# A change to a kernel

A Trainium2 kernel in raw Bass. Each change is traced through the code before it is run; then its result is given, and at the end why.

## The inputs

From the reference program:

~~~python
D_MODEL = 1024
BATCH = 1
SEQ = 1024
DEPTH = 2
GRID_W = 64
CTX_LEN = 256
D_MIX = D_MODEL
HEAD_DIM = 64
A_WIDTH = D_MIX // 2
A_HEADS = A_WIDTH // HEAD_DIM
A_KV_HEADS = A_HEADS // 4
A_GROUP = A_HEADS // A_KV_HEADS
B_WIDTH = D_MIX // 4
B_GROUPS = B_WIDTH // HEAD_DIM
CHUNK = 128
C_WIDTH = D_MIX // 4
C_HEADS = C_WIDTH // HEAD_DIM
C_QK_DIM = HEAD_DIM // 2
D_FF = 256 * ((8 * D_MODEL // 3 + 255) // 256)
CONV_W = 3
Q_BLOCK = 128
ROPE_THETA = 10000.0
EPS = 1e-6
N_MOD = 6
IN_SIZES = (A_WIDTH, A_KV_HEADS * HEAD_DIM, A_KV_HEADS * HEAD_DIM,
            B_WIDTH, B_WIDTH,
            C_WIDTH, C_WIDTH, C_WIDTH)
IN_SPLITS = tuple(int(s) for s in np.cumsum(IN_SIZES)[:-1])
D_IN = int(sum(IN_SIZES))
kernel_name = "hybrid_headgroup_dit_block"
_drawn_inputs = setup_inputs
def setup_inputs(seed: int = 0) -> dict:
    key = jax.random.key(seed)
    ks = jax.random.split(key, 26)
    nrm = lambda k, shp: jax.random.normal(k, shp, jnp.float32)
    L, D = DEPTH, D_MODEL
    return {
        "x": nrm(ks[0], (BATCH, SEQ, D)),
        "c": nrm(ks[1], (BATCH, D)),
        "ctx": nrm(ks[2], (BATCH, CTX_LEN, D)),
        "c_ctx": nrm(ks[3], (D,)),
        "w_mod": nrm(ks[4], (L, D, N_MOD * D)) * (0.5 * D ** -0.5),
        "b_mod": nrm(ks[5], (L, N_MOD * D)) * 0.01,
        "g_pre_mix": 1.0 + 0.02 * nrm(ks[6], (L, D)),
        "g_post_mix": 1.0 + 0.02 * nrm(ks[7], (L, D)),
        "w_in": nrm(ks[8], (L, D, D_IN)) * D ** -0.5,
        "gq_a": 1.0 + 0.02 * nrm(ks[9], (L, HEAD_DIM)),
        "gk_a": 1.0 + 0.02 * nrm(ks[10], (L, HEAD_DIM)),
        "gv_b": 1.0 + 0.02 * nrm(ks[11], (L, B_WIDTH)),
        "w_s": nrm(ks[12], (L, B_GROUPS, CHUNK, CHUNK)) * CHUNK ** -0.5,
        "b_s": nrm(ks[13], (L, B_GROUPS, CHUNK)) * 0.02,
        "lam_q1": nrm(ks[14], (L, C_QK_DIM)) * 0.1,
        "lam_k1": nrm(ks[15], (L, C_QK_DIM)) * 0.1,
        "lam_q2": nrm(ks[16], (L, C_QK_DIM)) * 0.1,
        "lam_k2": nrm(ks[17], (L, C_QK_DIM)) * 0.1,
        "g_sub_c": 1.0 + 0.02 * nrm(ks[18], (L, HEAD_DIM)),
        "w_out": nrm(ks[19], (L, D_MIX, D)) * D_MIX ** -0.5,
        "g_pre_ffn": 1.0 + 0.02 * nrm(ks[20], (L, D)),
        "g_post_ffn": 1.0 + 0.02 * nrm(ks[21], (L, D)),
        "w_up": nrm(ks[22], (L, D, 2 * D_FF)) * D ** -0.5,
        "w_conv": nrm(ks[23], (L, CONV_W, 2 * D_FF)) * CONV_W ** -0.5,
        "b_conv": nrm(ks[24], (L, 2 * D_FF)) * 0.02,
        "w_down": nrm(ks[25], (L, D_FF, D)) * D_FF ** -0.5,
    }
def setup_inputs(seed=0):
    import zlib
    import numpy as np
    out = dict(_drawn_inputs(seed))
    spreads = {}
    factors = {'g_pre_mix': 6.336,
     'g_post_mix': 6.464,
     'gq_a': 8.0,
     'gk_a': 8.0,
     'gv_b': 8.0,
     'b_s': 8.0,
     'lam_q1': 8.0,
     'lam_k1': 6.3,
     'lam_q2': 5.409,
     'lam_k2': 3.505,
     'g_sub_c': 55.915,
     'g_pre_ffn': 5.271,
     'g_post_ffn': 7.007,
     'b_conv': 5.467}
    for name, (base, spread) in spreads.items():
        noise = np.random.default_rng([zlib.crc32(name.encode()), seed]).standard_normal(out[name].shape)
        drawn = base * np.exp(spread * noise) if base else spread * noise
        out[name] = __import__('jax').numpy.asarray(drawn.astype(out[name].dtype))
    for name, factor in factors.items():
        out[name] = (out[name] * factor).astype(out[name].dtype)
    return out
~~~

## The kernel

This version passes the check below. Parts that the changes do not touch are left out, as marked.

~~~python
from contextlib import ExitStack
import numpy as np
import concourse.bass as bass
from concourse import mybir
F32 = mybir.dt.float32
F32R = mybir.dt.float32r
ALU = mybir.AluOpType
ACT = mybir.ActivationFunctionType
AX = mybir.AxisListType.X
P = 128
DEPTH = 2
D = 1024
SEQ = 1024
CTX_LEN = 256
GRID_W = 64
HD = 64
AH = 8
# ... lines 18 to 20 left out
CH = 4
CD = HD // 2
DFF = 2816
D_IN = 2048
N_MOD = 6
EPS = 1e-6
ROPE_THETA = 10000.0
KD = D // P
CT = CTX_LEN // P
NT = (CTX_LEN + SEQ) // P
# ... lines 31 to 33 left out
SHIFT_MIX, SCALE_MIX, GATE_MIX, SHIFT_FFN, SCALE_FFN, GATE_FFN = range(N_MOD)
LAM_INIT = [0.8 - 0.6 * float(np.exp(-0.3 * l)) for l in range(DEPTH)]
KV_COLS = [(1536, 2048, 0), (512, 768, 512)]
KV_N = 768
# ... lines 38 to 52 left out
QW_AT = 49056
QW_END = 143360
Y_AT = 151456
# ... lines 56 to 61 left out
    for width, at in ((HD, 0), (CD, HD)):
# ... lines 63 to 71 left out
def skewed(e, n, stages, ahead):
    last = max(lag for lag, _ in stages)
    assert ahead % 2 == 0 and n % 2 == 0 and ahead >= last
    for s in range(ahead):
        for lag, stage in stages:
# ... lines 77 to 83 left out
        for lag, stage in stages:
# ... lines 85 to 94 left out
class Phase:
    def __init__(self, nc, name):
        self.nc, self.name, self.ctx, self.sems = nc, name, ExitStack(), []
# ... lines 98 to 104 left out
    def sb(self, name, shape, dt=F32):
        return self.ctx.enter_context(self.nc.sbuf_tensor(f"{self.name}_{name}", shape, dt))
# ... lines 107 to 112 left out
    def within(self, arena):
        at, end = arena[0], arena[0] + arena[1]
        def place(name, shape, dt=F32):
            nonlocal at
            tile = self.nc.alloc_sbuf_tensor_at(f"{self.name}_{name}", shape, dt, offset=at)
            at += 4 * int(np.prod(shape[1:]))
            assert at <= end
            return tile
        return place
    def ps(self, name, shape, dt=F32):
        return self.ctx.enter_context(self.nc.psum_tensor(f"{self.name}_{name}", shape, dt))
    def sem(self, name):
        self.sems.append(self.nc.alloc_semaphore(f"{self.name}_{name}"))
        return self.sems[-1]
class SplitLoad:
    RING = 4
    def __init__(self, ph, dram, cols, n):
        self.dram, self.cols, self.n = dram.rearrange("(k p) c -> k p c", p=P), cols, n
        self.raw = ph.sb("w_raw", [P, self.RING, n])
        self.hi, self.lo = ph.sb("w_hi", [P, KD, n], F32R), ph.sb("w_lo", [P, KD, n], F32R)
        self.loaded = [ph.sem(f"w_loaded{i}") for i in range(self.RING)]
        self.hi_done, self.lo_done = ph.sem("w_hi_done"), ph.sem("w_lo_done")
    def sync(self, e):
        for k in range(KD):
            slot = k % self.RING
            if k >= self.RING:
                e.wait_ge(self.lo_done, k - self.RING + 1)
            for a, b, at in self.cols:
                e.dma_start(self.raw[:, slot, at:at + b - a], self.dram[k, :, a:b]).then_inc(self.loaded[slot], 16)
    def scalar(self, e):
        for k in range(KD):
            slot = k % self.RING
            e.wait_ge(self.loaded[slot], 16 * len(self.cols) * (k // self.RING + 1))
            e.copy(self.hi[:, k, :], self.raw[:, slot, :]).then_inc(self.hi_done, 1)
    def vector(self, e):
        for k in range(KD):
            e.wait_ge(self.hi_done, k + 1)
            e.tensor_tensor(self.lo[:, k, :], self.raw[:, k % self.RING, :], self.hi[:, k, :], ALU.subtract).then_inc(self.lo_done, 1)
    def ready(self, e, k):
        e.wait_ge(self.lo_done, k + 1)
class NormTurn:
    def __init__(self, ph, c, which, hT_d, t0):
        self.c, self.which, self.hT_d, self.t0 = c, which, hT_d, t0
        self.xn = ph.sb("xn", [P, 2, D])
        self.ss, self.ms, self.rs = (ph.sb(f"nt_{n}", [P, 2]) for n in ("ss", "ms", "rs"))
        self.tp = ph.ps("hT_turn", [P, KD, P])
        self.hf = ph.sb("hf", [P, 2, KD, P])
        self.hs = ph.sb("hs", [P, 2, 2, KD, P], F32R)
        self.ss_done, self.ms_done, self.rs_done = (ph.sem(f"nt_{n}") for n in ("ss_done", "ms_done", "rs_done"))
        self.xn_done = ph.sem("nt_xn_done")
        self.turned = ph.sem("nt_turned")
        self.mod_done = ph.sem("nt_mod_done")
        self.hi_done = ph.sem("nt_hi_done")
        self.lo_done = ph.sem("nt_lo_done")
        self.stored = [ph.sem("hT_stored0"), ph.sem("hT_stored1")]
# ... lines 168 to 218 left out
class Setup:
    def __init__(self, ph, l, c, inp, bank=None):
        self.l, self.c, self.inp = l, c, inp
# ... lines 222 to 229 left out
        for at, src in ((V_GMIX, inp["g_pre_mix"][l].rearrange("(r f) -> r f", f=P)),
                        (V_GFFN, inp["g_pre_ffn"][l].rearrange("(r f) -> r f", f=P)),
                        (V_TAP, inp["w_conv"][l].rearrange("w (r f) -> (w r) f", f=P)),
                        (V_BCONV, inp["b_conv"][l].rearrange("(r f) -> r f", f=P)),
                        (V_BS, inp["b_s"][l])):
# ... lines 235 to 244 left out
        l, c, inp = self.l, self.c, self.inp
        e.wait_ge(self.zeroed, 1)
        for at, n, src in self.pieces:
# ... lines 248 to 285 left out
class Modulation:
# ... lines 287 to 289 left out
    def __init__(self, ph, cs, inp, mod_d, groups, ring, accs, one_bank=False):
        self.one_bank = one_bank
        self.cs, self.mod_d, self.groups, self.ring, self.accs = cs, mod_d, groups, ring, accs
        self.sel, self.bias = ph.sb("m_sel", [P, 24, 32]), ph.sb("m_bias", [P, self.CW])
        self.zeroed, self.bias_in, self.sel_done = (ph.sem(f"m_{m}") for m in ("zeroed", "bias_in", "sel_done"))
        self.b_v = inp["b_mod"].rearrange("l (r c) -> (l r) c", c=self.CW)
        self.wm = ph.sb("m_wm", [P, ring, self.GRP, self.CW])
        self.rows = ph.sb("m_rows", [P, 2, self.CW])
        self.acc = ph.ps("m_acc", [P, accs, self.CW])
        self.turn = self.acc[:, 0, :].rearrange("p (b f) -> p b f", f=P) if one_bank else ph.ps("m_turn", [P, 4, P])[:, :, :]
        self.w_in = [ph.sem(f"m_w_in{i}") for i in range(ring)]
        self.w_used, self.rows_done, self.turned, self.ab_done = (ph.sem(f"m_{m}") for m in ("w_used", "rows_done", "turned", "ab_done"))
        self.stored = {gi: ph.sem(f"m_stored{gi}") for gi, (_, g) in enumerate(groups) if any(kind == "gate" for kind, _, _ in self.USES[g])}
        self.w_v = inp["w_mod"].rearrange("l (k p) (g j c) -> l g k p j c", p=P, g=self.NG, j=self.GRP)
        self.chunks = KD * len(groups)
        self.abs = [sum(2 for kind, _, _ in self.USES[g] if kind != "gate") for _, g in groups]
# ... lines 306 to 450 left out
class QueryLoads:
    HEAD = 4
    def __init__(self, nc, ph, l, c, x_of, w_in, tiles):
        self.c, self.x_of, self.tiles, self.w_v = c, x_of, tiles, w_in.rearrange("(k p) c -> p k c", p=P)
        place = QW_AT
        def at(name, shape, dt=F32, keep=False):
            nonlocal place
            tile = nc.alloc_sbuf_tensor_at(f"qw{l}_{name}", shape, dt, offset=place)
            if not keep:
                place += -(-4 * int(np.prod(shape[1:])) // 32) * 32
            assert place <= QW_END
            return tile
        self.x = at("x", [P, 2, D])
        self.ss, self.ms, self.rs = (at(f"n_{m}", [P, 2]) for m in ("ss", "ms", "rs"))
        self.w_raw = at("w_raw", [P, KD, Q_N], keep=True)
        self.w_lo, self.w_hi = at("w_lo", [P, KD, Q_N], F32R), at("w_hi", [P, KD, Q_N], F32R)
        self.sqj = at("sqj", [P, D])
        self.x_stored = ph.sem(f"qw{l}_x_stored")
        self.x_in, self.w_loaded = [ph.sem(f"qw{l}_x_in{i}") for i in range(2)], [ph.sem(f"qw{l}_w_loaded{i}") for i in range(KD // 2)]
        self.w_hi_done, self.w_lo_done = ph.sem(f"qw{l}_w_hi_done"), ph.sem(f"qw{l}_w_lo_done")
        self.ss_done, self.stat_done, self.xn_done = ph.sem(f"qw{l}_ss_done"), ph.sem(f"qw{l}_stat_done"), ph.sem(f"qw{l}_xn_done")
# ... lines 472 to 474 left out
        for a, b, at in Q_COLS:
# ... lines 476 to 496 left out
    def split_lo(self, e, k):
        e.wait_ge(self.w_hi_done, k + 1)
        e.tensor_tensor(self.w_lo[:, k, :], self.w_raw[:, k, :], self.w_hi[:, k, :], ALU.subtract).then_inc(self.w_lo_done, 1)
def front_phase(nc, l, c, ql, hT_d, q_d, y_d, rope_in, tiles, n_queries, ahead, kl):
    N, NQ = len(tiles), n_queries
    with Phase(nc, f"fr{l}") as ph:
# ... lines 503 to 506 left out
        raw = ph.sb("raw", [P, 2, AH * HD + 2 * CH * CD])
# ... lines 508 to 517 left out
        hp = ph.ps("hT_turn", [P, KD, P])
# ... lines 519 to 521 left out
        h_turned, mod_done, hi_done, lo_done = (ph.sem(m) for m in ("h_turned", "mod_done", "hi_done", "lo_done"))
# ... lines 523 to 582 left out
        def _(e):
            def hi(i, h):
# ... lines 585 to 759 left out
        def _(e):
# ... lines 761 to 768 left out
            def lo(i, h):
                u, ks = i % 2, slice(4 * h, 4 * h + 4)
# ... lines 771 to 863 left out
class KeyLoads:
    def __init__(self, nc, ph, w_in, hT_d, order):
        self.w_raw, self.w_lo = ph.pair("w_raw", "w_lo", [P, KD, KV_N])
        self.w_hi = nc.alloc_sbuf_tensor_at(f"{ph.name}_w_hi", [P, KD, KV_N], F32R, offset=KVW_AT)
        self.hs = nc.alloc_sbuf_tensor_at(f"{ph.name}_hs", [P, 2, 2, KD, P], F32R, offset=KVH_AT)
        self.w_v, self.hT_d, self.order = w_in.rearrange("(k p) c -> p k c", p=P), hT_d, order
        self.loaded, self.h_in = ph.sem("kvw_loaded"), [ph.sem("h_in0"), ph.sem("h_in1")]
        self.w_hi_done, self.w_lo_done = ph.sem("w_hi_done"), ph.sem("w_lo_done")
    def first(self, e):
        for a, b, at in KV_COLS:
# ... lines 874 to 879 left out
    def split_lo(self, e, k):
        e.wait_ge(self.w_hi_done, k + 1)
        e.tensor_tensor(self.w_lo[:, k, :], self.w_raw[:, k, :], self.w_hi[:, k, :], ALU.subtract).then_inc(self.w_lo_done, 1)
def kv_phase(nc, l, c, kl, hT_d, rope_in, fq, mod_of, setup_of, gk_in):
    N = NT
# ... lines 885 to 892 left out
    with Phase(nc, f"kv{l}") as ph:
# ... lines 894 to 896 left out
        ph.sb("place", [P, (KVH_END - ph.next_place()) // 4])
        assert ph.next_place() == KVH_END
        kv = ph.ps("kv", [P, 2, 1024])
        raw = ph.sb("raw", [P, 2, KV_N])
# ... lines 901 to 911 left out
        mm_done = ph.sem("mm_done")
# ... lines 913 to 1045 left out
        def _(e):
            def post_k(r):
# ... lines 1048 to 1075 left out
                e.tensor_tensor(stC[:, :, 1], kcr[:, u].unsqueeze(2).broadcast_to(wide), stC[:, :, 0], ALU.subtract).then_inc(post, 1)
# ... lines 1077 to 1091 left out
class FirstQueries:
    def __init__(self, nc, ph, l, stage, q_d, block):
        self.c_at = ph.next_place()
        self.quA = nc.alloc_sbuf_tensor_at(f"al{l}_quA", [P, 2, 8, P], F32R, offset=stage[0])
        self.quC = nc.alloc_sbuf_tensor_at(f"al{l}_quC", [P, 2, 8, P], F32R, offset=self.c_at)
        self.q_d, self.block = q_d, block
        self.qA_in, self.qC_in = [ph.sem(f"qA_in{i}") for i in range(2)], [ph.sem(f"qC_in{i}") for i in range(2)]
    def load_a(self, e, u):
        e.dma_start(self.quA[:, u].bitcast(F32), self.q_d[self.block, u]).then_inc(self.qA_in[u], 16)
    def load_c(self, e, u):
        e.dma_start(self.quC[:, u].bitcast(F32), self.q_d[self.block, 2 + u]).then_inc(self.qC_in[u], 16)
def attention_phase(nc, l, c, b0, KEYS, q_d, y_d, stage, fq, ahead):
    blocks, NK = len(KEYS), TOK
    STEPS, UNIT = 16, 8
    NS, NC, NU = STEPS * blocks, STEPS * blocks // 2, STEPS * blocks // 4
    HEAD = [0, 1, 4, 5, 2, 3, 6, 7]
    END = NS + 10
    HEADK, MID, MAIN_C = 1024, 256, 1536
    assert NK == HEADK + MID and MAIN_C == NK + MID
    WHOLE = {0: (0, 3), 1: (3, 6), 2: (6, NT)}
# ... lines 1112 to 1126 left out
        at, done = {}, 0
# ... lines 1128 to 1138 left out
    for n in range(END):
# ... lines 1140 to 1144 left out
        turns += [("TA", n - 1, 2)] if 0 <= n - 1 < NS and 2 in groups_a(n - 1) else []
        turns += [("TC", key_c(n), 2)] if key_c(n) is not None and 2 in groups_c(key_c(n)) else []
        turns += [("OC", unit_at(n, O_C), 0)] if unit_at(n, O_C) is not None else []
    turn_of = {what: at for at, what in enumerate(turns)}
    BANKS = 3
# ... lines 1150 to 1155 stand in the diff
        quA, quC, qA_in, qC_in = fq.quA, fq.quC, fq.qA_in, fq.qC_in
        yA, yC = st("yA", [P, 2, AH * HD]), st("yC", [P, 2, 4, HD])
        oTA, oTC = st("oTA", [P, 2, P]), st("oTC", [P, P])
        oc, sq = st("oc", [P, 4, HD]), st("sq", [P, 4, HD])
        prA, prC = ph.sb("prA", [P, 4, NK]), ph.sb("prC", [P, 3, NK])
# ... lines 1161 to 1169 left out
        maxA, maxC = ph.sem("maxA"), ph.sem("maxC")
# ... lines 1171 to 1239 left out
        def _(e):
# ... lines 1241 to 1326 left out
            for n in range(END):
# ... lines 1328 to 1358 left out
                    turn_a(n - 1, 2)
                if 2 in by_c:
# ... lines 1361 to 1366 stand in the diff
                e.wait_ge(sA_done, n + 1)
                if n >= 4:
                    e.wait_ge(tA_done, turnsA[n - 4])
                w = keys_of(n) * P
                e.tensor_scalar(prA[:, n % 4, 0:w], S[:, 0:w], -1.0, None, ALU.mult, ALU.min, nmA[:, n % 4:n % 4 + 1]).then_inc(maxA, 1)
            def max_c(n):
# ... lines 1373 to 1380 left out
                e.tensor_scalar(dst, S[:, at:at + w], -1.0, None, ALU.mult, ALU.min, nmC[:, n % 6:n % 6 + 1]).then_inc(maxC, 1)
# ... lines 1382 to 1442 left out
            for n in range(END):
# ... lines 1444 to 1462 left out
                if n < NS:
                    max_c(n)
                if unit_at(n, O_C) is not None:
                    finish_c(unit_at(n, O_C))
                if 0 <= n - 1 < NS:
# ... lines 1468 to 1474 stand in the diff
            def combine(k):
                unit, j, w = k // 2 % 4, k % 2, keys_of(2 * k) * P
# ... lines 1477 to 1497 left out
            for n in range(END):
                if octet_at(n, 15) is not None:
# ... lines 1500 to 1505 stand in the diff
                u = n // 4
                e.wait_ge(maxA, n + 1)
# ... lines 1508 to 1512 left out
            def exp_c(n):
                k, sub, u = n // 2, n % 2, n // 4
                e.wait_ge(maxC, n + 1)
# ... lines 1516 to 1522 left out
            def pa_out(n, g):
# ... lines 1524 to 1528 left out
                e.copy(ptA[:, ka:kb, pair % 3, n % 2, :], bank("TA", n, g)[:, 0:kb - ka, :]).then_inc(outA_act, 1)
            def pc_out(k):
# ... lines 1531 to 1535 left out
                e.copy(ptC[:, ka:kb, u % 2, k % 2, :], bank("TC", k, 0)[:, 0:kb - ka, :]).then_inc(outC_act, 1)
            def oT_a(u):
# ... lines 1538 to 1540 left out
                e.copy(oTA[:, :, :], bank("PVA", u, 0)[:, 0:2]).then_inc(oTA_done, 1)
            def oT_c(u):
# ... lines 1543 to 1545 left out
                e.copy(oTC[:, :], bank("PVC", u, 0)[:, 0]).then_inc(oTC_done, 1)
            for n in range(END):
# ... lines 1548 to 1555 left out
                if unit_at(n, PV_C) is not None:
                    oT_c(unit_at(n, PV_C))
                if n < NS:
# ... lines 1559 to 1565 stand in the diff
        self.y = nc.alloc_sbuf_tensor_at(f"wo{l}_y", [P, 2, D], F32, offset=Y_AT)
        self.y_in = [ph.sem(f"wo{l}_y_in{u}") for u in range(2)]
        self.raw = nc.alloc_sbuf_tensor_at(f"wo{l}_w_raw", [P, KD, D], F32, offset=WO_AT)
        self.lo = nc.alloc_sbuf_tensor_at(f"wo{l}_w_lo", [P, KD, D], F32R, offset=WO_AT)
        self.hi = nc.alloc_sbuf_tensor_at(f"wo{l}_w_hi", [P, KD, D], F32R, offset=WO_AT + 4 * KD * D)
# ... lines 1571 to 1576 stand in the diff
        for i in range(KD // 2):
            e.dma_start(self.raw[:, 2 * i:2 * i + 2, :], self.w_v[:, 2 * i:2 * i + 2, :]).then_inc(self.loaded[i], 16)
    def split_hi(self, e, k):
        e.wait_ge(self.loaded[k // 2], 16)
        e.copy(self.hi[:, k, :], self.raw[:, k, :]).then_inc(self.hi_done, 1)
# ... lines 1582 to 1592 stand in the diff
        self.raw = nc.alloc_sbuf_tensor_at(f"up{l}_u_raw", [P, 2, KD, P], F32, offset=U_AT)
        self.hi = nc.alloc_sbuf_tensor_at(f"up{l}_u_hi", [P, 2, KD, P], F32R, offset=U_AT + 8 * KD * P)
        self.lo = nc.alloc_sbuf_tensor_at(f"up{l}_u_lo", [P, 2, KD, P], F32R, offset=U_AT + 16 * KD * P)
        self.loaded, self.hi_done = [ph.sem(f"up{l}_in{s}") for s in range(2)], ph.sem(f"up{l}_hi_done")
        self.up_v = inp["w_up"][l].rearrange("(k p) (s c) -> p k s c", p=P, s=2)
    def first(self, e):
        for s in range(2):
            e.dma_start(self.raw[:, s], self.up_v[:, :, s, 0:P]).then_inc(self.loaded[s], 16)
    def split_hi(self, e, s):
        e.wait_ge(self.loaded[s], 16)
        e.copy(self.hi[:, s], self.raw[:, s]).then_inc(self.hi_done, 1)
    def split_lo(self, e, s):
        e.wait_ge(self.hi_done, s + 1)
        e.tensor_tensor(self.lo[:, s], self.raw[:, s], self.hi[:, s], ALU.subtract)
def gates(ph, inp, mod_d, l, which_gate, g_name, G, g):
# ... lines 1608 to 1613 left out
    def vector(e):
        e.wait_ge(g_in, 48)
        for v in range(2):
            e.tensor_tensor(G[:, v, :], G[:, v, :], g[:, :], ALU.mult).then_inc(g_done, 1)
        e.wait_ge(g_done, 2)
    return sync, vector
def mix_out_phase(nc, l, c, t0, inp, mod_d, y_d, x_of, xs_d, hT, wo, up, hv=None):
    N, LAG = NT - t0, 2
    HALF = N // 2
    with Phase(nc, f"mo{l}") as ph:
        w_hi, w_lo = wo.hi, wo.lo
        hf = ph.sb("hf", [P, KD, P])
        G = ph.sb("G", [P, 2, D])
        gates_sync, gates_vector = gates(ph, inp, mod_d, l, GATE_MIX, "g_post_mix", G, hf[:, :, :].rearrange("p k f -> p (k f)"))
        x, xn = ph.sb("x", [P, 2, D]), ph.sb("xn", [P, 2, D])
        ys = ph.sb("ys", [P, 2, 2, KD, P], F32R)
        assert ph.next_place() == Y_AT
        ph.sb("y_place", [P, 2, D])
        y, y_in = wo.y, wo.y_in
        yT, op, hp = ph.ps("yT", [P, KD, P]), ph.ps("op", [P, 2, D]), ph.ps("hT_turn", [P, KD, P])
        sso, mso, rso, ssx, msx, rsx = (ph.sb(m, [P, 2]) for m in ("sso", "mso", "rso", "ssx", "msx", "rsx"))
        x_in, x_stored = ([ph.sem(f"{m}{u}") for u in range(2)] for m in ("x_in", "x_stored"))
        assert ph.next_place() <= WO_AT
        y_turned, ys_hi, ys_lo, mm_done = (ph.sem(m) for m in ("y_turned", "ys_hi", "ys_lo", "mm_done"))
        sqo_done, sto_done, tn_done, sum_done = (ph.sem(m) for m in ("sqo_done", "sto_done", "tn_done", "sum_done"))
        sqx_done, stx_done, xn_done = (ph.sem(m) for m in ("sqx_done", "stx_done", "xn_done"))
        diff_done, x_hi, x_lo = ph.sem("diff_done"), ph.sem("x_hi"), ph.sem("x_lo")
        h_turned, mod_done, hi_done, lo_done = (ph.sem(m) for m in ("h_turned", "mod_done", "hi_done", "lo_done"))
# ... lines 1642 to 1645 left out
        def _(e):
            def load_y(i):
                if i >= 2:
                    e.wait_ge(y_turned, 2 * (i - 2) + 2)
                e.dma_start(y[:, i % 2, :], y_d[i + t0]).then_inc(y_in[i % 2], 16)
            def load_x(i):
# ... lines 1652 to 1654 left out
                e.dma_start(x[:, i % 2, :], x_of(i + t0)).then_inc(x_in[i % 2], 16)
            def store(i):
                e.wait_ge(sum_done, i + 1)
                e.dma_start(xs_d[i + t0], x[:, i % 2, :]).then_inc(x_stored[i % 2], 16)
# ... lines 1659 to 1680 left out
        def _(e):
            def y_hi(i, h):
                e.wait_ge(y_turned, 2 * i + h + 1)
                if i >= 2 and h == 0:
                    e.wait_ge(mm_done, i - 1)
                e.copy(ys[:, i % 2, 0, 4 * h:4 * h + 4, :], yT[:, 4 * h:4 * h + 4, :]).then_inc(ys_hi, 1)
            def square_o(i):
                u = i % 2
                e.wait_ge(mm_done, i + 1)
                if i >= 2:
                    e.wait_ge(h_turned, 2 * (i - 2) + 2)
                e.activation(xn[:, u, :], op[:, u, :], ACT.Square, scale=D ** -0.5, accum_out=sso[:, u:u + 1]).then_inc(sqo_done, 1)
            def square_x(i):
                u = i % 2
                e.wait_ge(sum_done, i + 1)
                e.activation(xn[:, u, :], x[:, u, :], ACT.Square, scale=D ** -0.5, accum_out=ssx[:, u:u + 1]).then_inc(sqx_done, 1)
# ... lines 1697 to 1701 left out
            def hi(i, h):
                e.wait_ge(mod_done, KD * i + 4 * h + 4)
                e.copy(hT[:, 0, 4 * h:4 * h + 4, i * P:(i + 1) * P], hf[:, 4 * h:4 * h + 4, :]).then_inc(hi_done, 1)
            def first_hi(i, h):
                e.wait_ge(mod_done, KD * i + 4 * h + 4)
                e.copy(hv.hi[1 + h][:, :, i * P:(i + 1) * P], hv.raw[:, 4 * h:4 * h + 4, i * P:(i + 1) * P]).then_inc(x_hi, 1)
            def second_hi(i):
# ... lines 1709 to 1716 stand in the diff
                if i + 1 < N:
                    y_hi(i + 1, 0)
                if 0 <= i - 1 < N:
                    square_x(i - 1)
                if 0 <= i - LAG < N and hv is None:
# ... lines 1722 to 1768 left out
        def _(e):
            def turn_y(i, h):
                if h == 0:
                    e.wait_ge(y_in[i % 2], 16 * (i // 2) + 16)
                if i:
                    e.wait_ge(ys_lo, 2 * (i - 1) + h + 1)
                for k in range(4 * h, 4 * h + 4):
                    ins = e.transpose(yT[:, k, :], y[:, i % 2, k * P:(k + 1) * P], c.ident[:, :])
                ins.then_inc(y_turned, 1)
# ... lines 1778 to 1785 left out
            def project(i, q):
                u, a = i % 2, 512 * (q // 2)
                if q == 0 and i >= 2:
                    e.wait_ge(tn_done, i - 1)
# ... lines 1790 to 1804 stand in the diff
                    if q % 2 == 0 and i + 1 < N:
                        turn_y(i + 1, q // 2)
                    if q % 2 == 1 and 0 <= i - LAG < N:
                        turn_h(i - LAG, q // 2)
        @block.vector
        def _(e):
            def y_lo(i, h):
                ks = slice(4 * h, 4 * h + 4)
                e.wait_ge(ys_hi, 2 * i + h + 1)
                e.tensor_tensor(ys[:, i % 2, 1, ks, :], yT[:, ks, :], ys[:, i % 2, 0, ks, :], ALU.subtract).then_inc(ys_lo, 1)
# ... lines 1815 to 1822 left out
            def modulate(i, h):
                v = stream(i)
                e.wait_ge(h_turned, 2 * i + h + 1)
                if i and hv is None:
                    e.wait_ge(lo_done, 2 * (i - 1) + h + 1)
# ... lines 1828 to 1830 left out
            def lo(i, h):
                ks, at = slice(4 * h, 4 * h + 4), slice(i * P, (i + 1) * P)
                e.wait_ge(hi_done, 2 * i + h + 1)
                e.tensor_tensor(hT[:, 1, ks, at], hf[:, ks, :], hT[:, 0, ks, at], ALU.subtract).then_inc(lo_done, 1)
            def first_lo(i, h):
                at = slice(i * P, (i + 1) * P)
                e.wait_ge(x_hi, 2 * i + h + 1)
                e.tensor_tensor(hv.lo[1 + h][:, :, at], hv.raw[:, 4 * h:4 * h + 4, at], hv.hi[1 + h][:, :, at],
                                ALU.subtract).then_inc(x_lo, 1)
            def second_lo(i):
# ... lines 1841 to 1851 stand in the diff
                    y_lo(i + 1, 0)
                for h in range(2):
                    if h and i + 1 < N:
                        y_lo(i + 1, 1)
                    if 0 <= i - LAG < N:
# ... lines 1857 to 1859 left out
                        if hv is None:
                            lo(i - LAG, h)
                        elif i - LAG < HALF:
                            first_lo(i - LAG, h)
                        elif i - LAG > HALF and h == 0:
                            second_lo(i - LAG - 1)
            if hv is not None:
                second_lo(N - 1)
def ffn_phase(nc, l, c, t0, inp, mod_d, hT, up_first, xs_d, out_of, nxt):
    n = NT - t0
    TOKS = n * P
    SEGS = [(0, CTX_LEN), (CTX_LEN, TOKS)] if t0 == 0 else [(0, TOKS)]
    CHUNKS = [(a, min(a + 512, TOKS)) for a in range(0, TOKS, 512)]
    UNITS = 2 * n
# ... lines 1874 to 1878 left out
    with Phase(nc, f"ff{l}") as ph:
# ... lines 1880 to 1885 left out
        assert ph.next_place() == U_AT
        u_raw, u_hi, u_lo = up_first.raw, up_first.hi, up_first.lo
        ph.sb("u_place", [P, 3, 2, KD, P])
        ss, ms, rs = (ph.sb(m, [P, n]) for m in ("ss", "ms", "rs"))
        x_in = [ph.sem("x_in0"), ph.sem("x_in1")]
        sq_done, pow_done, scaled, added = (ph.sem(m) for m in ("sq_done", "pow_done", "scaled", "added"))
        d_hi, d_lo = ph.sb("d_hi", [P, 2, D], F32R), ph.sb("d_lo", [P, 2, D], F32R)
        z = [ph.ps("z_gate", [P, 1536]), ph.ps("z_value", [P, 1536])]
        a_hi, a_lo = ph.sb("a_hi", [P, 2, TOKS], F32R), ph.sb("a_lo", [P, 2, TOKS], F32R)
        dn = ph.ps("dn", [P, 2, 512])
        x = [ph.sb("x", [P, D])[:, :], tz[1][:, 0:D]]
        G = u_raw[:, :, :, :].rearrange("p s k c -> p s (k c)")
        gates_sync, gates_vector = gates(ph, inp, mod_d, l, GATE_FFN, "g_post_ffn", G, d_raw[:, :])
        u_in, d_in = [ph.sem("u_in_gate"), ph.sem("u_in_value")], ph.sem("d_in")
        u_hi_done, d_hi_done = ph.sem("u_hi_done"), ph.sem("d_hi_done")
# ... lines 1901 to 1968 left out
        def _(e):
            e.sem_inc(up_done, 2)
            e.sem_inc(dn_done, UNITS)
            def up(j):
# ... lines 1973 to 2165 left out
class Halves:
    K = KD // 2
    T = SEQ // 2
    def __init__(self, nc, ph, outer, l, inp):
        K, T = self.K, self.T
        at = outer.next_place()
        self.raw = outer.sb("raw", [P, KD, SEQ])
        self.acc = nc.alloc_sbuf_tensor_at(f"{outer.name}_acc", [P, SEQ // P, D], F32, offset=at)
        self.hi, self.lo, self.sum = [None] * 7, [None] * 7, [None] * 7
# ... lines 2175 to 2181 left out
        hi = [at_u(f"hi{i}", 6 + i, F32R) for i in range(4)]
        lo = [at_u(f"lo{i}", 10 + i, F32R) for i in range(3)]
# ... lines 2184 to 2192 left out
        self.hi[n] = ph.sb(f"x{n}_hi", [P, self.K, self.T], F32R)
# ... lines 2194 to 2204 left out
    def sum_first(self, e, j, later=True):
# ... lines 2206 to 2209 left out
        e.tensor_tensor(self.first[:, :, :], self.w1g[:, :, :], self.w1v[:, :, :], ALU.subtract).then_inc(self.u_sum, 1)
# ... lines 2211 to 2213 left out
    def sum_mixed(self, e, j, later=True):
# ... lines 2215 to 2217 left out
        e.tensor_tensor(self.mixed[:, :, :], self.both[:, :, :], self.w1g[:, :, :], ALU.subtract).then_inc(self.u_sum, 1)
    def sum_last(self, e, j):
        e.wait_ge(self.in2g, j * 16 + 16)
        e.wait_ge(self.u_lo_done, j * 7 + 4)
        e.tensor_tensor(self.mixed[:, :, :], self.w2g[:, :, :], self.mixed[:, :, :], ALU.subtract).then_inc(self.u_sum, 1)
    def split_hi(self, e, j, n, later=True):
# ... lines 2224 to 2236 left out
            e.wait_ge(self.u_sum, j * 4 + 2)
        e.copy(self.u_hi[n][:, :, :], self.u_of[n][:, :, :]).then_inc(self.u_hi_done, 1)
    def split_lo(self, e, j, n):
        e.wait_ge(self.u_hi_done, j * 7 + (n + 1))
        e.tensor_tensor(self.u_lo[n][:, :, :], self.u_of[n][:, :, :], self.u_hi[n][:, :, :], ALU.subtract).then_inc(self.u_lo_done, 1)
def ffn_halves_phase(nc, l, c, inp, mod_d, hv, xs_d, out_of):
    N, T, K, LAST = SEQ // P, SEQ // 2, KD // 2, NF - 1
    M = 2 * N
    AFTER = {2: (0, 3), 3: (3, 6), 4: (6, 9), 5: (9, 12), 6: (12, 14)}
    AFTER_LAST = {2: (0, 4), 3: (4, 8), 4: (8, 12), 5: (12, 16), 6: (16, 16)}
    REGIONS = [(0, T - 1), (T - 1, SEQ)]
    FIRST = T // P - 1
    with Phase(nc, f"ff{l}") as ph:
        for n in range(3, 7):
            hv.operand(ph, n)
        assert ph.next_place() == UH_AT
        ph.sb("u_place", [P, 13, K, P])
        tz = [ph.sb("t_gate", [P, SEQ]), ph.sb("t_value", [P, SEQ])]
        a_hi, a_lo = ph.sb("a_hi", [P, SEQ], F32R), ph.sb("a_lo", [P, SEQ], F32R)
        d_raw, d_hi, d_lo = ph.sb("d_raw", [P, D]), ph.sb("d_hi", [P, D], F32R), ph.sb("d_lo", [P, D], F32R)
        ss, ms, rs = (ph.sb(m, [P, N]) for m in ("ss", "ms", "rs"))
        zg, zv, ze = ph.ps("z_gate", [P, SEQ]), ph.ps("z_value", [P, SEQ]), ph.ps("z_extra", [P, T])
        z = [zg, zv]
        one, value, extra = tz[0][:, 0:T], tz[0][:, T:SEQ], tz[1][:, T:SEQ]
        dn = ph.ps("dn", [P, 3, 512])
        acc, raw = hv.acc, hv.raw
        free = hv.free
        x = [nc.alloc_sbuf_tensor_at(f"ff{l}_x{t}", [P, D], F32, offset=free + 4 * D * t) for t in range(N)]
        G = nc.alloc_sbuf_tensor_at(f"ff{l}_G", [P, D], F32, offset=free + 4 * D * N)
        g = nc.alloc_sbuf_tensor_at(f"ff{l}_g", [P, D], F32, offset=free + 4 * D * (N + 1))
        x_in, g_in, g_done = [ph.sem(f"x_in{t}") for t in range(N)], ph.sem("gate_in"), ph.sem("gate_done")
        x_sum, x_hi, x_lo = ([ph.sem(f"x{n}_{m}") for n in range(3, 7)] for m in ("summed", "hi_done", "lo_done"))
# ... lines 2269 to 2357 left out
        def _(e):
            def up(j, n, out, more=False):
# ... lines 2360 to 2671 left out
def hybrid_block_kernel(nc, inp, out, probe=None):
    mod_d = nc.dram_tensor("mod_d", (DEPTH, 2, N_MOD * D), F32, kind="Internal").ap()
    xs_d = nc.dram_tensor("xs_d", (NT, P, D), F32, kind="Internal").ap()
    hT_d = nc.dram_tensor("hT_d", (NT, P, 2, KD, P), F32, kind="Internal").ap()
    q_d = nc.dram_tensor("q_d", (NT // 2, 4, P, 8, P), F32, kind="Internal").ap()
    y_d = nc.dram_tensor("y_d", (NT, P, D), F32, kind="Internal").ap()
    x_v = inp["x"].rearrange("b (t p) d -> (b t) p d", p=P)
    ctx_v = inp["ctx"].rearrange("b (t p) d -> (b t) p d", p=P)
    out_v = out.rearrange("b (t p) d -> (b t) p d", p=P)
    with Phase(nc, "c") as ph:
        loads = ph
        shared = Consts()
        shared.ident = ph.sb("ident", [P, P])
# ... lines 2685 to 2697 left out
        for l, c in enumerate(cs):
            last = l == DEPTH - 1
            t0 = CT if last else 0
            x_of = (lambda t: xs_d[t]) if l else first_layer_tile(ctx_v, x_v)
            tiles = list(range(t0, NT)) + list(range(t0))
            with Phase(nc, f"st{l}") as outer:
                stage = (outer.next_place(), 4 * KD * KV_N)
                kl = KeyLoads(nc, outer, inp["w_in"][l], hT_d, tiles)
                with Phase(nc, f"qw{l}") as weights:
                    assert weights.next_place() == QW_AT
                    weights.sb("place", [P, (QW_END - QW_AT) // 4])
                    if l == 0:
                        ql = QueryLoads(nc, loads, l, c, x_of, inp["w_in"][l], tiles)
                        pre_phase(nc, cs, inp, mod_d, ql)
                    front_phase(nc, l, c, ql, hT_d, q_d, y_d, inp["rope"], tiles, NT - t0, l == 0, kl)
                with Phase(nc, f"keys{l}") as keys:
                    at = keys.within((KEYS_AT, 4 * (4 * TOK + 2 * CH * TOK + NT * (AKV + CH) * HD)))
                    c.kA, c.kC = at("kA", [P, 4, TOK], F32R), at("kC", [P, 2 * CH, TOK], F32R)
                    c.v = at("v", [P, NT, AKV + CH, HD])
                    wo = OutLoads(nc, loads, l, inp, y_d, t0)
                    b0 = t0 // 2
                    fq = FirstQueries(nc, keys, l, stage, q_d, b0)
                    kv_phase(nc, l, c, kl, hT_d, inp["rope"], fq,
                             lambda ph: Modulation(ph, cs, inp, mod_d, [(l, 1), (l, 2)] + ([] if last else [(1, 0)]), 2, 1, True),
                             None if last else lambda ph, mod: Setup(ph, 1, cs[1], inp, mod.turn),
                             inp["gk_a"][l] if last else None)
                    attention_phase(nc, l, c, b0, ([] if last else [CT]) + [NT] * ((NT - CT) // 2), q_d, y_d, stage, fq, wo)
            with Phase(nc, f"h{l}") as outer:
                if last:
                    hv = Halves(nc, loads, outer, l, inp)
                    mix_out_phase(nc, l, c, t0, inp, mod_d, y_d, x_of, xs_d, None, wo, None, hv)
                    ffn_halves_phase(nc, l, c, inp, mod_d, hv, xs_d, lambda t: out_v[t - CT])
                    continue
                up = UpLoads(nc, loads, l, inp)
                hT = outer.sb("hT", [P, 2, KD, (NT - t0) * P], F32R)
                mix_out_phase(nc, l, c, t0, inp, mod_d, y_d, x_of, xs_d, hT, wo, up)
                ql = QueryLoads(nc, loads, l + 1, cs[l + 1], lambda t: xs_d[t], inp["w_in"][l + 1], list(range(CT, NT)) + list(range(CT)))
                ffn_phase(nc, l, c, t0, inp, mod_d, hT, up, xs_d, lambda t: xs_d[t], ql)
_INS = ["x", "c", "ctx", "c_ctx", "w_mod", "b_mod", "g_pre_mix", "g_post_mix", "w_in", "gq_a", "gk_a", "gv_b", "w_s", "b_s",
        "lam_q1", "lam_k1", "lam_q2", "lam_k2", "g_sub_c", "w_out", "g_pre_ffn", "g_post_ffn", "w_up", "w_conv", "b_conv", "w_down"]
def kernel(**inputs):
    import concourse.bacc as _bacc
    from concourse.bass_utils import run_bass_kernel_spmd as _run
    nc = _bacc.Bacc("TRN2", target_bir_lowering=False, num_devices=1)
    arrays, inp = {}, {}
    host = {name: np.ascontiguousarray(inputs[name]) for name in _INS}
    host["ident"], host["rope"] = np.eye(P, dtype=np.float32), rope_tables()
    for name, a in host.items():
        arrays[f"in_{name}_dram"] = a
        inp[name] = nc.dram_tensor(f"in_{name}_dram", a.shape, mybir.dt.from_np(a.dtype), kind="ExternalInput").ap()
# ... lines 2748 to 2751 left out
~~~

## The check

Each version is built for the chip and then run in the instruction-level simulator with its race detector on. The run must end, and the outputs must be finite and agree with the reference within bounds. A version can fail by a data race, a semaphore race, a deadlock, NaN or inf, wrong values, a read of memory that it has not written, or a refusal by the build. The simulator fills memory that was never written with NaN and refuses most reads of bytes that still belong to an earlier tile.

## Change 1, to the kernel above

~~~diff
--- before.py
+++ after.py
@@ -1150,6 +1150,7 @@
     with Phase(nc, f"al{l}") as ph:
         S = ph.ps("S", [P, 2 * NK])
         ring = ph.ps("ring", [P, BANKS, 4, P])
+        yT, op = S[:, 0:D].rearrange("p (k f) -> p k f", f=P), S[:, D:2 * D]
         st = ph.within(stage)
         assert ph.next_place() == fq.c_at
         st("first_quA", [P, 2, 8, P]), ph.sb("first_quC", [P, 2, 8, P])
@@ -1361,6 +1362,12 @@
                     turn_c(k, 2)
                 if unit_at(n, O_C) is not None:
                     out_c(unit_at(n, O_C))
+                if n == NS + 2:
+                    e.wait_ge(maxA, NS)
+                    e.wait_ge(maxC, NS)
+                    ahead.turn_first(e, yT, c.ident)
+            ahead.project_hi(e, op)
+            ahead.project_lo(e, op, 0)
         @block.vector
         def _(e):
             def max_a(n):
@@ -1468,7 +1475,7 @@
                     pa_out(n - 1)
                 if k is not None and 2 in groups_c(k):
                     pc_out(k, 2)
-                ahead.vector_tail(e, n - NS)
+                ahead.vector_tail(e, n - NS, yT)
         @block.gpsimd
         def _(e):
             PC = 4
@@ -1500,6 +1507,7 @@
                     stats(octet_at(n, 15))
                 if n % 2 == 1 and n // 2 < NC:
                     combine(n // 2)
+            ahead.last_lo(e)
         @block.scalar
         def _(e):
             def exp_a(n):
@@ -1559,7 +1567,7 @@
                     for g in A_ACT:
                         if g in groups_a(n):
                             pa_out(n, g)
-                ahead.scalar_tail(e, n - NS)
+                ahead.scalar_tail(e, n - NS, yT)
 class OutLoads:
     def __init__(self, nc, ph, l, inp, y_d, t0):
         self.y_d, self.t0 = y_d, t0
@@ -1571,6 +1579,43 @@
         self.loaded = [ph.sem(f"wo{l}_in{i}") for i in range(KD // 2)]
         self.hi_done, self.lo_done = ph.sem(f"wo{l}_hi_done"), ph.sem(f"wo{l}_lo_done")
         self.w_v = inp["w_out"][l].rearrange("(k p) c -> p k c", p=P)
+        self.ys = nc.alloc_sbuf_tensor_at(f"wo{l}_ys", [P, 2, KD, P], F32R, offset=Y_AT - 16 * KD * P)
+        self.y_turned, self.ys_hi, self.ys_lo = (ph.sem(f"wo{l}_{m}") for m in ("y_turned", "ys_hi", "ys_lo"))
+        self.last_lo_done = ph.sem(f"wo{l}_last_lo_done")
+    def turn_first(self, e, yT, ident):
+        e.wait_ge(self.y_in[0], 16)
+        for k in range(KD):
+            ins = e.transpose(yT[:, k, :], self.y[:, 0, k * P:(k + 1) * P], ident[:, :])
+            if k % 4 == 3:
+                ins.then_inc(self.y_turned, 1)
+    def first_hi(self, e, yT):
+        for h in range(2):
+            e.wait_ge(self.y_turned, h + 1)
+            e.copy(self.ys[:, 0, 4 * h:4 * h + 4, :], yT[:, 4 * h:4 * h + 4, :]).then_inc(self.ys_hi, 1)
+    def first_lo(self, e, yT):
+        for h in range(2):
+            ks = slice(4 * h, 4 * h + 4)
+            e.wait_ge(self.ys_hi, h + 1)
+            e.tensor_tensor(self.ys[:, 1, ks, :], yT[:, ks, :], self.ys[:, 0, ks, :], ALU.subtract).then_inc(self.ys_lo, 1)
+    def last_lo(self, e):
+        e.wait_ge(self.hi_done, KD)
+        e.tensor_tensor(self.lo[:, KD - 1, :], self.raw[:, KD - 1, :], self.hi[:, KD - 1, :], ALU.subtract).then_inc(self.last_lo_done, 1)
+    def project_hi(self, e, op):
+        for a in (0, 512):
+            for k in range(KD):
+                if a == 0:
+                    e.wait_ge(self.hi_done, k + 1)
+                    e.wait_ge(self.ys_lo, k // 4 + 1)
+                e.matmul(op[:, a:a + 512], self.ys[:, 1, k, :], self.hi[:, k, a:a + 512], start=k == 0, stop=False, skip_group_check=True)
+                e.matmul(op[:, a:a + 512], self.ys[:, 0, k, :], self.hi[:, k, a:a + 512], start=False, stop=False, skip_group_check=True)
+    def project_lo(self, e, op, a):
+        for k in range(KD):
+            if a == 0 and k < KD - 1:
+                e.wait_ge(self.lo_done, k + 1)
+            elif a == 0:
+                e.wait_ge(self.last_lo_done, 1)
+            ins = e.matmul(op[:, a:a + 512], self.ys[:, 0, k, :], self.lo[:, k, a:a + 512], start=False, stop=k == KD - 1, skip_group_check=True)
+        return ins
     def first(self, e):
         for u in range(2):
             e.dma_start(self.y[:, u, :], self.y_d[self.t0 + u]).then_inc(self.y_in[u], 16)
@@ -1582,11 +1627,15 @@
     def split_lo(self, e, k):
         e.wait_ge(self.hi_done, k + 1)
         e.tensor_tensor(self.lo[:, k, :], self.raw[:, k, :], self.hi[:, k, :], ALU.subtract).then_inc(self.lo_done, 1)
-    def scalar_tail(self, e, n):
+    def scalar_tail(self, e, n, yT):
+        if n == 3:
+            self.first_hi(e, yT)
         for k in {2: range(2), 3: range(2, KD)}.get(n, ()):
             self.split_hi(e, k)
-    def vector_tail(self, e, n):
-        for k in {3: range(2), 4: range(2, 3), 7: range(3, 5), 9: range(5, KD - 1)}.get(n, ()):
+    def vector_tail(self, e, n, yT):
+        if n == 4:
+            self.first_lo(e, yT)
+        for k in {3: range(2), 7: range(2, 4), 9: range(4, KD - 1)}.get(n, ()):
             self.split_lo(e, k)
 class UpLoads:
     def __init__(self, nc, ph, l, inp):
@@ -1709,8 +1758,7 @@
                 at = slice((i - HALF) * P, (i - HALF + 1) * P)
                 e.wait_ge(diff_done, i - HALF + 1)
                 e.copy(hv.hi[0][:, :, at], hv.sum[0][:, :, at]).then_inc(x_hi, 1)
-            for h in range(2):
-                y_hi(0, h)
+            e.sem_inc(ys_hi, 2)
             for i in range(N + LAG):
                 if 0 <= i - 1 < N:
                     square_o(i - 1)
@@ -1790,15 +1838,15 @@
                 if q < 2:
                     e.wait_ge(ys_lo, 2 * i + q + 1)
                 for k in range(4 * (q % 2), 4 * (q % 2) + 4):
-                    if i == 0 and q < 2:
-                        e.wait_ge(wo.lo_done, k + 1)
                     ins = product(e, op[:, u, a:a + 512], (ys[:, u, 0, k, :], ys[:, u, 1, k, :]),
                                   (w_hi[:, k, a:a + 512], w_lo[:, k, a:a + 512]), k == 0, k == KD - 1)
                 if q == 3:
                     ins.then_inc(mm_done, 1)
+            e.sem_inc(y_turned, 2)
             for h in range(2):
-                turn_y(0, h)
-            for i in range(N + LAG):
+                turn_y(1, h)
+            wo.project_lo(e, op[:, 0, :], 512).then_inc(mm_done, 1)
+            for i in range(1, N + LAG):
                 for q in range(4):
                     if i < N:
                         project(i, q)
@@ -1841,11 +1889,10 @@
                 at = slice((i - HALF) * P, (i - HALF + 1) * P)
                 e.wait_ge(x_hi, 2 * HALF + i - HALF + 1)
                 e.tensor_tensor(hv.lo[0][:, :, at], hv.sum[0][:, :, at], hv.hi[0][:, :, at], ALU.subtract).then_inc(x_lo, 1)
-            for h in range(2):
-                y_lo(0, h)
-            wo.split_lo(e, KD - 1)
-            gates_vector(e)
+            e.sem_inc(ys_lo, 2)
             for i in range(N + LAG):
+                if i == 1:
+                    gates_vector(e)
                 if 0 <= i - 1 < N:
                     residual(i - 1)
                 if i + 1 < N:
~~~

### Trace

1. The hunks, in order.
- a. Attention PSUM: `yT` views `S[:, 0:1024]`, `op` views `S[:, 1024:2048]`.
- b. TensorE: at `n == NS + 2` waits on `maxA`, `maxC`, then `turn_first`; after the loop `project_hi`, `project_lo(e, op, 0)`.
- c. `vector_tail` gets `yT`.
- d. GpSimd: `last_lo` after its loop.
- e. `scalar_tail` gets `yT`.
- f. `OutLoads`: new `ys` at `Y_AT - 16 * KD * P`, four semaphores, six methods.
- g. Tails: `first_hi` at n=3, `first_lo` at n=4, `split_lo` rescheduled.
- h. Mix-out ScalarE: `y_hi(0, h)` becomes `sem_inc(ys_hi, 2)`.
- i. Mix-out TensorE: `wo.lo_done` wait dropped, `sem_inc(y_turned, 2)`, `turn_y(1, h)`, `project_lo(..., 512)` raising `mm_done`, loop from i=1.
- j. Mix-out VectorE: `sem_inc(ys_lo, 2)`, last `split_lo` dropped, `gates_vector` at i=1.

2. PSUM addresses. NK = 1280, so `S` is 2560 floats, five banks; `ring` is three banks. `yT` is floats 0..1023 (banks 0, 1), attention `op` floats 1024..2047 (banks 2, 3), provided `S` starts at bank 0. Mix-out allocates `yT` (2 banks), `op` `[P, 2, D]` (4 banks), `hp` (2 banks) in that order, so `op[:, 0, :]` is banks 2, 3. The addresses coincide by intent; the names do not.

3. Does `turn_first` overwrite scores still being read? The printed readers of `S` are `max_a` and `max_c`, each raising its semaphore once per n, n < NS. `wait_ge(maxA, NS)` and `wait_ge(maxC, NS)` cover the last ones. The sources of `exp_a` and `exp_c` are left out; `max_a` copies its scores out into `prA`. VectorE runs `max_c(NS-1)` at trip NS-1, earlier than NS+2, so no cycle forms here.

4. Turn, hi, lo chain. `turn_first` waits `y_in[0] >= 16`, raises `y_turned` at k=3 and k=7; matmuls complete in program order by the Trainium skill, "TensorE: Matmul & The Clock Gate". `first_hi` h=0 waits 1 and reads bank 0 while TensorE may write bank 1: different banks. `first_lo` h=0 waits `ys_hi >= 1`, reads bank 0 while ScalarE reads bank 1. h=1 waits 2. One PSUM input per `tensor_tensor`, F32R output in SBUF like `y_lo`. Clean.

5. Deadlock in the tails? TensorE at NS+2 needs `y_in[0]`; where `ahead.first` is issued is left out. ScalarE at NS+3 needs `y_turned`, from TensorE trip NS+2. VectorE `split_lo(0..1)` at tail 3 needs `hi_done >= 2` (scalar tail 2); `first_lo` at tail 4 needs scalar tail 3. `split_lo` covers k = 0,1; 2,3; 4,5,6, so `lo_done` ends at 7, which is the largest wait in `project_lo` (k=6 waits 7); k=7 waits `last_lo_done >= 1`. `hi_done` ends at 8, met by `project_hi` and `last_lo`. All waits point backwards in trip number or come after the loops.

6. `project_hi` and `project_lo`. At a=0, k waits `hi_done >= k+1` and `ys_lo >= k//4+1`; `ys_lo` implies `ys_hi`. At a=512 the waits were already passed on the same queue. `start` at k=0 clears bank 2 for a=0 and bank 3 for a=512. `project_lo(0)` adds hi·lo in bank 2 and stops. Bank 3 is left with an open group. TensorE writes banks 2, 3 while VectorE may still read bank 1 only before `ys_lo >= 2`: disjoint banks. `self.lo` aliases `raw`; `project_hi` reads only `hi`, so the in-place subtracts do not touch it.

7. `last_lo` on GpSimd: SBUF operands only, ordered after `split_hi(7)` by `hi_done >= 8`, which follows the load. Whether GpSimd may write an F32R output the Trainium skill does not say; the printed passing code does not show which engine runs line 1076. An open risk of refusal.

8. Is the new `ys` region free in attention? 151456 − 16384 = 135072, size 2·8·128·4 = 8192 bytes, up to 143264. The attention phase holds `prA` (20480 bytes), `prC` (15360 bytes), `first_quC` and others from `fq.c_at`; the allocations of the others and `KEYS_AT` are left out, so overlap cannot be formed. In mix-out, `ys` is `[P, 2, 2, KD, P]`, 16384 bytes ending at `Y_AT`, so `wo.ys` is exactly its slot 0. Slot 0 is rewritten by `y_hi(2, 0)`, which waits `mm_done >= 1`, raised by the last `project_lo` matmul. That closes it.

9. Pre-counted semaphores in mix-out. `y_turned`: TensorE's `sem_inc` gives 2, `turn_y(1, ·)` 3 and 4; `y_hi(1, h)` waits 3, 4; `load_y(2)` waits 2. `turn_y(1, h)` waits `y_in[1] >= 16` and `ys_lo >= 1, 2`, met by VectorE's `sem_inc` jump 0→2. Later increments all follow waits on those counts. The passing `ffn_phase` uses `sem_inc` for counting ahead; each semaphore here has one incrementing engine, which issues the `sem_inc` before its other increments, so counts stay unambiguous. `load_y(2)` overwrites `y[:, 0]`, last read in attention, ordered by the phase end (lines left out).

10. Loop from i=1. q=0: `project(1, 0)` waits `ys_lo >= 3`, then `turn_y(2, 0)` waits 3; i−LAG = −1 skips `turn_h`. The dropped trip 0 held only `project(0, ·)` and `turn_y(1, ·)`, both replaced. `mm_done` reaches 1 from `project_lo`, i+1 from `project(i, 3)`. `gates_vector` at i=1 precedes `residual(0)`; it uses `hf` as `g` before `modulate(0)` at i=2. Its wait `g_done >= 2` travels with it.

11. Who writes `op[:, 0, :]` of tile `mo_op` before its first read? `project(0, ·)` is gone. Columns 512..1023 get only `start=False` matmuls from `project_lo`, which add onto bits and data left by attention's `S`. Columns 0..511 get no write at all under `mo{l}_op` before `square_o(0)`: `e.activation(xn[:, u, :], op[:, u, :], ACT.Square, ...)` after `mm_done >= 1`. Bank 2 was last written as `al{l}_S`. The Trainium skill, "PSUM — Partial Sum Buffer", says data and bits belong to physical PSUM and persist, so the chip would give right values, but the check refuses a read of bytes belonging to an earlier tile. The SBUF carry-overs keep one name (`wo.y`, `wo.ys`, `wo.hi`); this PSUM carry-over changes name. `mo_op` is a fresh `psum_tensor`, and the accumulate in bank 3 has the same defect, possibly earlier.

12. Weighing. A refusal of the F32R write on GpSimd (step 7) would come first but is unsupported by anything printed. The overlap of `wo.ys` (step 8) is undecidable. The stale-tile read in step 11 follows from printed lines on every schedule, in layer 0's mix-out phase: `square_o(0)` reads `op[:, 0, 0:512]`, never written under that tile. The forecast is a refused read of another tile's data.

Verdict before the run: it reads memory that it has not written, or goes out of bounds (chance of passing: 30 in 100).

### Result

The version read memory that it had not written, or went out of bounds.

~~~text
RuntimeError: Attempt to read data for psum tensor mo0_op (id: 13) accessed memory that's potentially conflicting with
  - al0_S (line 123, 
~~~

## Trying a fix

Step 11 found this fault: `mo0_op` (id: 13) is the tile it calls `mo_op`, and `al0_S` is the attention owner. Line 123, `Phase.ps`, belongs to the `al0_S` entry, where the message is cut. A repair must carry one PSUM tensor through both phases.

~~~diff
--- before.py
+++ after.py
@@ -1148,7 +1148,9 @@
     turn_of = {what: at for at, what in enumerate(turns)}
     BANKS = 3
+    ahead.held = ExitStack()
+    psum = ahead.psum = ahead.held.enter_context(nc.psum_tensor(f"am{l}_psum", [P, 2 * NK + BANKS * 4 * P], F32))
     with Phase(nc, f"al{l}") as ph:
-        S = ph.ps("S", [P, 2 * NK])
-        ring = ph.ps("ring", [P, BANKS, 4, P])
+        S = psum[:, 0:2 * NK]
+        ring = psum[:, 2 * NK:2 * NK + BANKS * 4 * P].rearrange("p (b g f) -> p b g f", b=BANKS, f=P)
         yT, op = S[:, 0:D].rearrange("p (k f) -> p k f", f=P), S[:, D:2 * D]
         st = ph.within(stage)
@@ -1670,5 +1672,5 @@
     N, LAG = NT - t0, 2
     HALF = N // 2
-    with Phase(nc, f"mo{l}") as ph:
+    with wo.held, Phase(nc, f"mo{l}") as ph:
         w_hi, w_lo = wo.hi, wo.lo
         hf = ph.sb("hf", [P, KD, P])
@@ -1680,5 +1682,7 @@
         ph.sb("y_place", [P, 2, D])
         y, y_in = wo.y, wo.y_in
-        yT, op, hp = ph.ps("yT", [P, KD, P]), ph.ps("op", [P, 2, D]), ph.ps("hT_turn", [P, KD, P])
+        yT = wo.psum[:, 0:D].rearrange("p (k f) -> p k f", f=P)
+        op = wo.psum[:, D:3 * D].rearrange("p (u d) -> p u d", d=D)
+        hp = wo.psum[:, 3 * D:4 * D].rearrange("p (k f) -> p k f", f=P)
         sso, mso, rso, ssx, msx, rsx = (ph.sb(m, [P, 2]) for m in ("sso", "mso", "rso", "ssx", "msx", "rsx"))
         x_in, x_stored = ([ph.sem(f"{m}{u}") for u in range(2)] for m in ("x_in", "x_stored"))
~~~

Tile 0's sums are now written and read through one tensor, held until mix-out ends. It has 2560 + 1536 = 4096 floats, all eight banks, and mix-out's views need 1024 + 2048 + 1024, so addresses stay. The new risks are a PSUM allocation that outlives the `keys` and `st` phases, views handed to left-out lines that used tensors, and a race or an SBUF overlap of `wo.ys` that the first fault hid. A pass is more likely than not. Chance of passing: 72 in 100.

The patched version passed the check.

The run confirms that one held tensor satisfies the check; it was not run on a chip. The patched program issues the same operations and waits, at likely the same addresses, so mainly the check falls quiet. One tensor now fixes the address match. "A repair must carry one PSUM tensor" is too strong: a copy to SBUF could carry the partial sum. "so addresses stay" guesses at the allocator. No printed overlap is lost, and no other such PSUM carry-over is printed.

## Why change 1 failed

The deciding rule is the check's: most reads of bytes that still belong to an earlier tensor are refused. The message names the read of `mo0_op` and the earlier tensor `al0_S`. Before the change, `project(0, q)` protected these lines, because its `k == 0` matmul started each half under the name that `square_o(0)` reads.

Likely only the check objects. By the Trainium skill, "PSUM — Partial Sum Buffer", data and written-bits persist in physical PSUM, provided that both tensors lie on banks 2 and 3.

The trace in hindsight. Step 11 decided it, prepared by step 2. The accumulate that step 11 calls "possibly earlier" does run before `square_o(0)`; only which access the check refused stays open.

Step 2 left open whether `S` starts at bank 0; the message confirms only that the two tensors overlap. Step 9 says too much with "Later increments all follow waits on those counts". The rise of `y_turned` to 3 by `turn_y(1, 0)` has no printed order after the wait of `load_y(2)` for 2. It is safe because it follows, in the same queue, the `sem_inc` that the wait counted.

Steps 3, 5, 8 and 9 rested in part on left-out lines.

The build accepted the F32R write of `last_lo` on GpSimd (step 7), since the run reached mix-out. The patched version touches neither `last_lo` nor the place of `wo.ys` (step 8), and it passed, so neither is a fault for the check.

To carry over. When a change carries a partial matmul sum in PSUM from one phase into the next, check that the writer and the later accumulator or reader use views of the same live tensor. Two separately allocated tensors may use the same banks one after the other, but the check refuses a read through the later one of bytes that were written only through the earlier one.
